# A change to a kernel

A Trainium2 kernel in Tile for eight cores. Each change is traced through the code before it is run; then its result is given, and at the end why.

## The inputs

From the reference program:

~~~python
D_MODEL = 1024
BATCH = 1
SEQ = 128
DEPTH = 2
DEC_BATCH = 1
DEC_SEQ = 512
PAST_LEN = 128
GRID_W = 64
N_MIXERS = 2
N_ATTN_LAYERS = (DEPTH + 1) // 2
N_CHUNK_LAYERS = DEPTH // 2
N_HEADS = 8
Q_RANK = 512
KV_RANK = 256
QK_NOPE = 128
QK_ROPE = 64
QK_DIM = QK_NOPE + QK_ROPE
V_DIM = 128
ATTN_WIDTH = N_HEADS * V_DIM
ATTN_IN = Q_RANK + KV_RANK + QK_ROPE + ATTN_WIDTH
AXIS_ROPE = QK_ROPE // 2
ROPE_THETA = 10000.0
Q_BLOCK = 128
CHUNK = 128
MLP_GROUPS = 8
MLP_WIDTH = 2 * D_MODEL
MLP_IN = 3 * MLP_WIDTH
EPS = 1e-6
kernel_name = 'hybrid_mla_chunkmlp_diffusion_step'
_drawn_inputs = setup_float32
def setup_float32(seed: int = 0) -> dict:
    key = jax.random.key(0)
    ks = jax.random.split(key, 24)
    f32 = jnp.float32
    nrm = lambda k, shape, s: jax.random.normal(k, shape, f32) * s
    gain = lambda k, shape: 1.0 + 0.02 * jax.random.normal(k, shape, f32)
    D = D_MODEL
    return {
        'x_prompt': nrm(ks[0], (BATCH, SEQ, D), 1.0),
        'x_sample': nrm(ks[1], (DEC_BATCH, DEC_SEQ, D), 1.0),
        'cache_ckv': nrm(ks[2], (DEC_BATCH, N_ATTN_LAYERS, PAST_LEN, KV_RANK), 1.0),
        'cache_kpe': nrm(ks[3], (DEC_BATCH, N_ATTN_LAYERS, PAST_LEN, QK_ROPE), 1.0),
        'c': nrm(ks[4], (DEC_BATCH, D), 1.0),
        'c_ctx': nrm(ks[5], (D,), 1.0),
        'norm_g': gain(ks[6], (DEPTH, D)),
        'w_mod': nrm(ks[7], (DEPTH, D, 3 * D), 0.5 * D ** -0.5),
        'b_mod': nrm(ks[8], (DEPTH, 3 * D), 0.02),
        'attn_w_in': nrm(ks[9], (N_ATTN_LAYERS, D, ATTN_IN), D ** -0.5),
        'attn_q_norm_g': gain(ks[10], (N_ATTN_LAYERS, Q_RANK)),
        'attn_kv_norm_g': gain(ks[11], (N_ATTN_LAYERS, KV_RANK)),
        'attn_w_uq': nrm(ks[12], (N_ATTN_LAYERS, Q_RANK, N_HEADS * QK_DIM), Q_RANK ** -0.5),
        'attn_w_ukv': nrm(ks[13], (N_ATTN_LAYERS, KV_RANK, N_HEADS * (QK_NOPE + V_DIM)), KV_RANK ** -0.5),
        'attn_w_o': nrm(ks[14], (N_ATTN_LAYERS, ATTN_WIDTH, D), ATTN_WIDTH ** -0.5),
        'mlp_w_in': nrm(ks[15], (N_CHUNK_LAYERS, D, MLP_IN), D ** -0.5),
        'mlp_v_norm_g': gain(ks[16], (N_CHUNK_LAYERS, MLP_WIDTH)),
        'mlp_v_norm_b': nrm(ks[17], (N_CHUNK_LAYERS, MLP_WIDTH), 0.02),
        'mlp_w_s': nrm(ks[18], (N_CHUNK_LAYERS, MLP_GROUPS, CHUNK, CHUNK), CHUNK ** -0.5),
        'mlp_b_s': 1.0 + nrm(ks[19], (N_CHUNK_LAYERS, MLP_GROUPS, CHUNK), 0.02),
        'mlp_w_o': nrm(ks[20], (N_CHUNK_LAYERS, MLP_WIDTH, D), MLP_WIDTH ** -0.5),
        'final_norm_g': gain(ks[21], (D,)),
    }
def setup_float32(seed=0):
    import zlib
    import numpy as np
    out = dict(_drawn_inputs(seed))
    spreads = {}
    factors = {'cache_ckv': 8.0,
     'cache_kpe': 8.0,
     'norm_g': 2.801,
     'attn_q_norm_g': 8.0,
     'attn_kv_norm_g': 2.824,
     'mlp_v_norm_g': 34.06,
     'mlp_v_norm_b': 31.12,
     'mlp_b_s': 33.128,
     'final_norm_g': 7.346}
    for name, (base, spread) in spreads.items():
        noise = np.random.default_rng([zlib.crc32(name.encode()), seed]).standard_normal(out[name].shape)
        drawn = base * np.exp(spread * noise) if base else spread * noise
        out[name] = __import__('jax').numpy.asarray(drawn.astype(out[name].dtype))
    for name, factor in factors.items():
        out[name] = (out[name] * factor).astype(out[name].dtype)
    return out
def setup_inputs():
    return {k: jnp.asarray(v).astype(jnp.bfloat16) for k, v in setup_float32(0).items()}
~~~

## The kernel

This version passes the check below.

~~~python
import ml_dtypes
import numpy as np
import concourse.bass as bass
from concourse import mybir
from concourse.libnrt import PhysicalAddress, get_dma_mask_from_physical, logical_to_physical_core_id
G = [list(range(8))]
BF = mybir.dt.bfloat16
F32 = mybir.dt.float32
HF = mybir.dt.float16
ACT = mybir.ActivationFunctionType
ALU = mybir.AluOpType
AX = mybir.AxisListType
WIDTHS = (384, 320, 320)
PIECES = [slice(sum(WIDTHS[:q]), sum(WIDTHS[:q + 1])) for q in range(len(WIDTHS))]
EPS = 1e-6
CORES = ("core_a", "core_b", "hbm")
def input_shard_spec():
    return {
        "x_prompt": (None, CORES, None),
        "x_sample": (None, CORES, None),
        "w_mod": (None, None, CORES),
        "b_mod": (None, CORES),
        "attn_w_uq": (None, None, CORES),
        "attn_w_ukv": (None, None, CORES),
        "mlp_v_norm_g": (None, CORES),
        "mlp_v_norm_b": (None, CORES),
        "mlp_w_s": (None, CORES, None, None),
        "mlp_b_s": (None, CORES, None),
    }
def _rope_table():
    inv = 1.0 / (10000.0 ** (np.arange(0, 32, 2, dtype=np.float32) / 32))
    tab = np.zeros((64, 8, 2, 80), np.float32)
    tab[:, :, 0, :16] = 1.0
    for d in range(64):
        e, i = d % 32, d % 16
        for r in range(8):
            pos = np.full(64, r, np.float32) if d < 32 else np.arange(64, dtype=np.float32)
            ang = (pos * inv[i]).astype(np.float32)
            tab[d, r, 0, 16:] = np.cos(ang)
            tab[d, r, 1, 16:] = np.sin(ang) if e < 16 else -np.sin(ang)
    return tab
def _rope_sum():
    f = np.concatenate([np.arange(64), np.arange(64) ^ 16])
    return f[:, None] == f[None, :]
def kernel(tc, ins, outs):
    nc = tc.nc
    with tc.sbuf_pool(name="sb", bufs=1) as sb, tc.sbuf_pool(name="wk", bufs=2) as wk, \
            tc.psum_pool(name="ps", bufs=4) as ps:
        E = mybir.EngineType
        with tc.manual_schedule(engines={E.PE, E.Activation, E.DVE, E.SP}):
            body(tc, nc, ins, outs, sb, wk, ps)
def body(tc, nc, ins, outs, sb, wk, ps):
    def T(shape, dt, name, tag=None):
        return sb.tile(shape, dt, name=name, tag=tag or name)
    def W(shape, dt, name):
        return wk.tile(shape, dt, name=name)
    def W3(shape, dt, name):
        return wk.tile(shape, dt, name=name, bufs=3)
    def P(shape, dt=F32):
        return ps.tile(shape, dt, name="pb", tag="pb")
    def P2(shape, dt=F32):
        return ps2.tile(shape, dt, name="pS", tag="pS")
    def warm(n):
        t = P([128, 512])
        for _ in range(n):
            nc.tensor.matmul(t[:], ones_1[:], wsrc[:])
    def gather(stream, *sends):
        with tc.collective(replica_groups=G, shared_outs=[s[0] for s in sends], sems=len(sends), stream=stream) as cc:
            for r, (dst, src, pattern, mode) in zip(cc.sems, sends):
                n = cc.remote_dma_broadcast_einops(dst, src, remote_sem=r, **{mode: pattern})
                cc.wait_inc(r, n, acquire=[dst])
    mm = nc.tensor.matmul
    V = nc.vector
    A = nc.scalar
    Q = nc.gpsimd
    S = nc.sync
    def after(later, earlier):
        tc.add_manual_dep(later.ins, earlier.ins.name,
                          mybir.DependencyInfo(mybir.DependencyClass.Sync, mybir.DependencyReason.DATA),
                          reason="load order")
        return later
    def rows(w, p=128):
        return w.rearrange("(j p) n -> p j n", p=p)
    tabn = _rope_table()
    bf = ml_dtypes.bfloat16
    cst = np.zeros((128, 256), np.float32)
    cst[:, :128] = np.eye(128)
    cst[:, 128:] = _rope_sum()
    cst_d = nc.inline_tensor(cst.astype(bf), name="cst")
    tab_d = nc.inline_tensor(tabn, name="ropetab")
    taball = tabn[:, :, :, 16:].transpose(0, 2, 1, 3).reshape(64, 2, 512)
    taball_d = nc.inline_tensor(np.ascontiguousarray(taball).astype(np.float16), name="ropeall")
    eps = T([128, 1], F32, "eps")
    V.memset(eps[:], EPS)
    wsrc = T([128, 512], BF, "wsrc")
    V.memset(wsrc[:], 1.0)
    ones_1 = T([128, 128], BF, "ones_1")
    V.memset(ones_1[:], 1.0)
    lnsc = T([128, 1], F32, "lnsc")
    V.memset(lnsc[:], float(-0.5 * np.log(192.0)))
    cond = T([16, 128], BF, "cond")
    cs = T([128, 256], BF, "cs")
    x = T([80, 1024], BF, "x")
    vrA = T([16, 128], BF, "vrA")
    vrM = T([6, 128], BF, "vrM")
    vrB = T([18, 128], BF, "vrB")
    wm0 = T([128, 8, 384], BF, "wm0", "wm")
    win = rows(ins["attn_w_in"][0])
    wc = T([128, 8, 832], BF, "wc", "big13")
    S.dma_start(out=cs[:], in_=cst_d[:])
    A.dma_start(out=cond[8:16, :], in_=ins["c"].rearrange("a (j p) -> (a j) p", p=128))
    S.dma_start(out=cond[0:8, :], in_=ins["c_ctx"].rearrange("(j p) -> j p", p=128))
    A.dma_start(out=x[0:16, :], in_=ins["x_prompt"][0])
    S.dma_start(out=x[16:80, :], in_=ins["x_sample"][0])
    A.dma_start(out=vrM[:], in_=ins["b_mod"].rearrange("l (j p) -> (l j) p", p=128))
    S.dma_start(out=wm0[:], in_=rows(ins["w_mod"][0]))
    A.dma_start(out=vrA[:], in_=ins["norm_g"].rearrange("l (j p) -> (l j) p", p=128))
    A.preload_act_table_set("natural_log_exp_and_others")
    S.dma_start(out=wc[:, :, 512:832], in_=win[:, :, 512:832])
    for r0, n, ap in ((0, 4, ins["attn_q_norm_g"]), (4, 2, ins["attn_kv_norm_g"]), (14, 2, ins["mlp_v_norm_g"]),
                      (16, 2, ins["mlp_v_norm_b"])):
        Q.dma_start(out=vrB[r0:r0 + n, :], in_=ap.rearrange("a (j p) -> (a j) p", p=128))
    Q.dma_start(out=vrB[6:14, :], in_=ins["final_norm_g"].rearrange("(j p) -> j p", p=128))
    pid = S.partition_id()
    cc_t = T([128, 256], BF, "cckv")
    S.dma_start(out=cc_t[:], in_=ins["cache_ckv"][0, 0])
    ck_t = T([128, 64], BF, "ckpe")
    S.dma_start(out=ck_t[:], in_=ins["cache_kpe"][0, 0])
    tab1 = T([64, 2, 80], F32, "tab1")
    S.dma_start(out=tab1[:], in_=tab_d[:, bass.ds(pid, 1), :, :].rearrange("p r a t -> p (r a) t"))
    ident = cs[:, 0:128]
    sel = cs[:, 128:256]
    identh = T([128, 128], HF, "identh")
    ones_q = T([128, 128], BF, "ones_q")
    V.memset(ones_q[:], 1.0 / 512)
    ones_kv = T([128, 128], BF, "ones_kv")
    V.memset(ones_kv[:], 1.0 / 256)
    ones_d = T([128, 128], BF, "ones_d")
    V.memset(ones_d[:], 1.0 / 1024)
    one = T([128, 1], F32, "one")
    V.memset(one[:], 1.0)
    mhalf = T([128, 8], F32, "mhalf")
    V.memset(mhalf[:], -0.5)
    warm(4)
    pc = P([128, 16], BF)
    nc.tensor.transpose(pc[:], cond[:], ident[0:16, 0:16])
    cth = T([128, 16], F32, "cth")
    A.activation(cth[:], pc[:], ACT.Exp, scale=-1.0)
    V.tensor_scalar(cth[:], cth[:], 1.0, None, ALU.add)
    condT = T([128, 2, 8], HF, "condT")
    V.reciprocal(cth[:], cth[:])
    V.tensor_tensor(condT[:].rearrange("p a b -> p (a b)"), pc[:], cth[:], ALU.mult)
    V.tensor_copy(identh[:], ident)
    warm(5)
    xsq = T([80, 1024], BF, "xsq", "x2k")
    xss = T([80, 2], F32, "xss")
    xrs = T([80, 1], F32, "xrs")
    A.activation(xsq[:, 0:512], x[:, 0:512], ACT.Square, accum_out=xss[:, 0:1])
    V.scalar_tensor_tensor(xsq[:, 512:1024], x[:, 512:1024], 1.0, x[:, 512:1024], ALU.mult, ALU.mult, accum_out=xss[:, 1:2])
    V.tensor_scalar(xss[:, 1:2], xss[:, 1:2], 1.0 / 1024, EPS, ALU.mult, ALU.add)
    A.activation(xrs[:], xss[:, 0:1], ACT.Ln, scale=1.0 / 1024, bias=xss[:, 1:2])
    A.activation(xrs[:], xrs[:], ACT.Exp, scale=-0.5)
    xn = T([80, 1024], HF, "xn")
    xn_done = V.tensor_scalar(xn[:], x[:], xrs[:], None, ALU.mult)
    vT = T([128, 40], F32, "vT")
    px = P([128, 8, 80], BF)
    for j in range(8):
        nc.tensor.transpose(px[:, j, :], x[:, j * 128:(j + 1) * 128], ident[0:80, 0:80])
    xT = T([128, 8, 80], F32, "xT")
    A.copy(xT[:], px[:])
    warm(4)
    pvM = P([128, 6], BF)
    nc.tensor.transpose(pvM[:], vrM[:], ident[0:6, 0:6])
    V.tensor_copy(vT[:, 16:22], pvM[:])
    def modulation(w, brow, name, stream):
        pm = P([128, 3, 2])
        for b in range(3):
            for j in range(8):
                mm(pm[:, b, :], w[:, j, b * 128:(b + 1) * 128], condT[:, :, j], start=(j == 0), stop=(j == 7))
        ms = T([128, 3, 2], F32, name + "s")
        last = V.tensor_tensor(ms[:], pm[:], vT[:, brow:brow + 3].unsqueeze(2).broadcast_to([128, 3, 2]), ALU.add)
        M = T([128, 8, 6], F32, name)
        gather(stream, (M[:], ms[:].rearrange("p a b -> p (a b)"), "R p f -> S p R f", "repeat"))
        Mv = M[:].rearrange("p r (b c) -> p (r b) c", c=2)
        return Mv[:, 0:8, :], Mv[:, 8:16, :], Mv[:, 16:24, :], last
    sh0, sc0, g0, m0_sent = modulation(wm0, 16, "M0", "m0")
    pxn = P([128, 8, 80], HF)
    for j in range(8):
        nc.tensor.transpose(pxn[:, j, :], xn[:, j * 128:(j + 1) * 128], identh[0:80, 0:80])
    pvA = P([128, 16], BF)
    nc.tensor.transpose(pvA[:], vrA[:], ident[0:16, 0:16])
    xnT = T([128, 8, 80], HF, "xnT")
    V.tensor_copy(xnT[:], pxn[:])
    V.tensor_copy(vT[:, 0:16], pvA[:])
    after(S.dma_start(out=wc[:, :, 0:512], in_=win[:, :, 0:512]), xn_done)
    wukv = T([128, 2, 256], BF, "wukv")
    S.dma_start(out=wukv[:], in_=rows(ins["attn_w_ukv"][0]))
    wuq = T([128, 4, 256], BF, "wuq")
    V.memset(wuq[:, :, 192:256], 0.0)
    S.dma_start(out=wuq[:, :, 0:192], in_=rows(ins["attn_w_uq"][0]))
    tabq = T([64, 2, 512], HF, "tabq")
    S.dma_start(out=tabq[:], in_=taball_d[:, :, :])
    warm(7)
    A0 = T([128, 8, 2], F32, "A0")
    V.scalar_tensor_tensor(A0[:], sc0, 1.0, vT[:, 0:8].unsqueeze(2).broadcast_to([128, 8, 2]), ALU.add, ALU.mult)
    hT = T([128, 8, 80], HF, "hT")
    def span(c):
        return (0, 16) if c == 0 else (16, 80)
    shp = [128, 8, 16]
    Q.tensor_tensor(hT[:, :, 0:16], xnT[:, :, 0:16], A0[:, :, 0:1].broadcast_to(shp), ALU.mult)
    h_prompt = Q.tensor_tensor(hT[:, :, 0:16], hT[:, :, 0:16], sh0[:, :, 0:1].broadcast_to(shp), ALU.add)
    Yall = T([80, 8 * 1024], BF, "Y")
    Y = [Yall[:, 8 * f.start:8 * f.stop].rearrange("p (r n) -> p r n", r=8) for f in PIECES]
    after(Q.memset(Y[0], 0.0), h_prompt)
    for j in range(8):
        if j in (1, 4, 7):
            A.activation(hT[:, j, 16:80], xnT[:, j, 16:80], ACT.Identity, scale=A0[:, j, 1:2], bias=sh0[:, j, 1:2])
        else:
            V.tensor_scalar(hT[:, j, 16:80], xnT[:, j, 16:80], A0[:, j, 1:2], sh0[:, j, 1:2], ALU.mult, ALU.add)
    qg, kg, fg, vg_, vb_ = 22, 26, 28, 36, 38
    pk = P([128, 3, 80])
    for b in range(3):
        for j in range(8):
            m = 128 if b < 2 else 64
            mm(pk[0:m, b, :], wc[:, j, (4 + b) * 128:(4 + b) * 128 + m], hT[:, j, :], start=(j == 0), stop=(j == 7))
    pvB = P([128, 18], BF)
    nc.tensor.transpose(pvB[:], vrB[:], ident[0:18, 0:18])
    V.tensor_copy(vT[:, 22:40], pvB[:])
    csq = T([128, 6, 80], BF, "csq")
    A.activation(csq[:, 4:6, :], pk[:, 0:2, :], ACT.Square)
    pqs = [P([128, 2, 80]) for _ in range(2)]
    def proj(b):
        for j in range(8):
            mm(pqs[b // 2][:, b % 2, :], wc[:, j, b * 128:(b + 1) * 128], hT[:, j, :], start=(j == 0), stop=(j == 7))
    pst = P([128, 80])
    for b in range(2):
        mm(pst[:], ones_kv[:], csq[:, 4 + b, :], start=(b == 0), stop=(b == 1))
    pcc = P([128, 3, 128], BF)
    nc.tensor.transpose(pcc[:, 0, :], cc_t[:, 0:128], ident)
    nc.tensor.transpose(pcc[:, 1, :], cc_t[:, 128:256], ident)
    nc.tensor.transpose(pcc[0:64, 2, :], ck_t[:], ident)
    warm(2)
    for b in range(4):
        proj(b)
    crk = T([128, 80], F32, "crk")
    A.activation(crk[:], pst[:], ACT.Ln, bias=eps[:])
    A.activation(crk[:], crk[:], ACT.Exp, scale=-0.5)
    cpT = T([128, 3, 128], BF, "cpT")
    A.copy(cpT[:, 0:2, :], pcc[:, 0:2, :])
    A.copy(cpT[0:64, 2, :], pcc[0:64, 2, :])
    csp = T([128, 7, 16], HF, "csp")
    css = T([128, 3, 64], HF, "css")
    for r in range(2):
        V.tensor_tensor(css[64 * r:64 * r + 64, 2, :], pk[0:64, 2, 16:80], tab1[:, r, 16:80], ALU.mult)
    for b in range(2):
        ck_sent = V.scalar_tensor_tensor(css[:, b, :], pk[:, b, 16:80], vT[:, kg + b:kg + b + 1], crk[:, 16:80], ALU.mult, ALU.mult)
    Ck = T([128, 3, 8, 64], HF, "Ck", "Ck")
    gather("ck", (Ck[:], css[:], "R p b t -> S p b R t", "repeat"))
    for r in range(2):
        V.tensor_tensor(csp[64 * r:64 * r + 64, 2, :], pk[0:64, 2, 0:16], tab1[:, r, 0:16], ALU.mult)
    for b in range(2):
        V.scalar_tensor_tensor(csp[:, b, :], pk[:, b, 0:16], vT[:, kg + b:kg + b + 1], crk[:, 0:16], ALU.mult, ALU.mult)
    cqr = T([128, 4, 80], HF, "cqr")
    for k in range(2):
        cq_sent = V.tensor_tensor(cqr[:, 2 * k:2 * k + 2, :], pqs[k][:], vT[:, qg + 2 * k:qg + 2 * k + 2].unsqueeze(2).broadcast_to([128, 2, 80]), ALU.mult)
    Cq = T([128, 4, 8, 64], HF, "Cq")
    for k in range(2):
        b = slice(2 * k, 2 * k + 2)
        gather("cq%d" % k, (Cq[:, b], cqr[:, b, 16:80], "R p b t -> S p b R t", "repeat"))
    for k in range(2):
        A.activation(csq[:, 2 * k:2 * k + 2, :], pqs[k][:], ACT.Square)
    pkp = P([128, 3, 128])
    for j in range(2):
        mm(pkp[:, 0, :], wukv[:, j, 0:128], cpT[:, j, :], start=(j == 0), stop=(j == 1))
    for j in range(2):
        mm(pkp[:, 1, :], cpT[:, j, :], wukv[:, j, 128:256], start=(j == 0), stop=(j == 1))
    mm(pkp[:, 2, :], sel[0:64, :], cpT[0:64, 2, :])
    cKV = T([128, 3, 128], HF, "cKV")
    A.copy(cKV[:], pkp[:])
    warm(1)
    crq = T([128, 80], F32, "crq")
    pst0 = P([128, 80])
    for b in range(4):
        mm(pst0[:], ones_q[:], csq[:, b, :], start=(b == 0), stop=(b == 3))
    A.activation(crq[:], pst0[:], ACT.Ln, bias=eps[:])
    rq_sent = A.activation(crq[:], crq[:], ACT.Exp, scale=-0.5, bias=lnsc[:])
    A.preload_act_table_set("exp_and_others")
    rqrow = T([1, 2, 64], BF, "rqrow")
    V.tensor_copy(rqrow[:, 0, :], crq[0:1, 16:80])
    V.tensor_tensor(rqrow[:, 1, :], crq[0:1, 16:80], rqrow[:, 0, :], ALU.subtract)
    RQ = T([1, 2, 8, 64], BF, "RQ")
    gather("rq", (RQ[:], rqrow[:], "R p a t -> S p a R t", "repeat"))
    cp_sent = V.tensor_tensor(csp[:, 3:7, :], cqr[:, :, 0:16], crq[:, 0:16].unsqueeze(1).broadcast_to([128, 4, 16]), ALU.mult)
    Cp = T([128, 8, 112], HF, "Cp")
    gather("cp", (Cp[:], csp[:].rearrange("p a b -> p (a b)"), "R p f -> S p R f", "repeat"))
    wz = T([128, 8, 1024], BF, "wz", "big16")
    after(S.dma_start(out=wz[:, :, 0:256], in_=win[:, :, 832:1088]), cq_sent)
    after(S.dma_start(out=wz[:, :, 256:512], in_=win[:, :, 1088:1344]), cp_sent)
    wo = T([128, 8, 1024], BF, "wo")
    wod = rows(ins["attn_w_o"][0])
    S.dma_start(out=wz[:, :, 512:1024], in_=win[:, :, 1344:1856])
    wm1 = T([128, 8, 384], BF, "wm1", "wm")
    S.dma_start(out=wm1[:], in_=rows(ins["w_mod"][1]))
    wi = T([128, 8, 768], BF, "wi", "big13")
    wmi = rows(ins["mlp_w_in"][0])
    S.dma_start(out=wo[:, :, 0:512], in_=wod[:, :, 0:512])
    S.dma_start(out=wo[:, :, 512:768], in_=wod[:, :, 512:768])
    sz = T([128, 8, 80], HF, "sz")
    zth = T([128, 8, 80], F32, "zth", "f2560")
    def gate(pz, blocks):
        for i, b in enumerate(blocks):
            for j in range(8):
                mm(pz[:, 80 * i:80 * i + 80], wz[:, j, b * 128:(b + 1) * 128], hT[:, j, :], start=(j == 0), stop=(j == 7))
    def gate_act(pz, blocks):
        n = 80 * len(blocks)
        zv = zth[:, blocks[0]:blocks[-1] + 1, :].rearrange("p a b -> p (a b)")
        A.activation(zv, pz[:, 0:n], ACT.Tanh, scale=0.5)
        return V.scalar_tensor_tensor(sz[:, blocks[0]:blocks[-1] + 1, :].rearrange("p a b -> p (a b)"), zv, 1.0, pz[:, 0:n], ALU.add, ALU.mult)
    def ck(b):
        return Ck[:, b, :, :].rearrange("p r t -> p (r t)")
    knT = T([128, 512], HF, "knT")
    krT = T([128, 512], HF, "krT")
    vS = T([128, 4, 128], HF, "vS")
    pkr = P([128, 512])
    mm(pkr[:], sel, ck(2))
    A.copy(krT[:], pkr[:])
    pkn = P([128, 512])
    for j in range(2):
        mm(pkn[:], wukv[:, j, 0:128], ck(j), start=(j == 0), stop=(j == 1))
    V.tensor_copy(knT[:], pkn[:])
    Qs = T([128, 2, 512], HF, "Qs", "Qs")
    pqr = P([64, 512])
    pqn = P([128, 512])
    for js in (range(2), range(2, 4)):
        for dst, c in ((pqr, slice(128, 192)), (pqn, slice(0, 128))):
            for j in js:
                mm(dst[:], wuq[:, j, c], Cq[:, j, :, :].rearrange("p r t -> p (r t)"), start=(j == 0), stop=(j == 3))
    for h in range(2):
        c = slice(256 * h, 256 * h + 256)
        for r in range(2):
            V.tensor_tensor(Qs[64 * r:64 * r + 64, 1, c], pqr[:, c], tabq[:, r, c], ALU.mult)
        A.copy(Qs[:, 0, c], pqn[:, c])
    Cpv = Cp[:].rearrange("p r (b t) -> p r b t", t=16)
    Cc = T([128, 7, 128], HF, "Cc")
    for b in (0, 1, 2, 3, 4, 5, 6):
        g0_after = Q.tensor_copy(Cc[:, b, :].rearrange("p (r t) -> p r t", t=16), Cpv[:, :, b, :])
    Qc = T([128, 2, 128], HF, "Qc")
    pKV = T([128, 3, 128], HF, "pKV")
    def head_values():
        pvs = P([128, 4, 128])
        for kt in range(4):
            for j in range(2):
                mm(pvs[:, kt, :], ck(j)[:, kt * 128:(kt + 1) * 128], wukv[:, j, 128:256], start=(j == 0), stop=(j == 1))
        return pvs
    def prompt_keys():
        pkr2 = P([128, 3, 128])
        for j in range(2):
            mm(pkr2[:, 0, :], wukv[:, j, 0:128], Cc[:, j, :], start=(j == 0), stop=(j == 1))
        for j in range(2):
            mm(pkr2[:, 1, :], Cc[:, j, :], wukv[:, j, 128:256], start=(j == 0), stop=(j == 1))
        mm(pkr2[:, 2, :], sel, Cc[:, 2, :])
        A.copy(pKV[:], pkr2[:])
    def prompt_query():
        pq2 = P([128, 2, 128])
        for b in range(2):
            for j in range(4):
                mm(pq2[:, b, :], wuq[:, j, 128 * b:128 * b + 128], Cc[:, 3 + j, :], start=(j == 0), stop=(j == 3))
        return pq2
    def qrow(b, q0):
        return Qc[:, b, :] if q0 == 512 else Qs[:, b, q0:q0 + 128]
    G0 = T([128, 8, 80], F32, "G0")
    for c in range(2):
        b, e = span(c)
        g0_after = after(Q.tensor_copy(G0[:, :, b:e], g0[:, :, c:c + 1].broadcast_to([128, 8, e - b])), g0_after)
    for q in range(1, len(Y)):
        after(Q.memset(Y[q], 0.0), g0_after)
    attn_psum = tc.psum_pool(name="ps2", bufs=2)
    ps2 = attn_psum.__enter__()
    osend = T([128, 8, 80], HF, "osend")
    own = (512, knT[:], krT[:])
    old = (128, cKV[:, 0, :], cKV[:, 2, :])
    prm = (128, pKV[:, 0, :], pKV[:, 2, :])
    VS5 = [vS[:, k, :] for k in range(4)] + [cKV[:, 1, :]]
    jobs = [(0, [own, old], VS5), (128, [own, old], VS5), (256, [own, old], VS5), (384, [own, old], VS5),
            (512, [prm], [pKV[:, 1, :]])]
    st = [dict() for _ in jobs]
    def scores(i):
        q0, keys, vts = jobs[i]
        n = 128 * len(vts)
        Sp = P2([128, 640])
        o = 0
        for w, kn, kr in keys:
            mm(Sp[:, o:o + w], qrow(0, q0), kn, start=True, stop=False)
            mm(Sp[:, o:o + w], qrow(1, q0), kr, start=False, stop=True)
            o += w
        st[i].update(n=n, S=Sp)
    def rowmax(i):
        n, Sp = st[i]["n"], st[i]["S"]
        mx = W3([128, 1], F32, "mx")
        V.tensor_reduce(mx[:], Sp[:, 0:n], AX.X, ALU.max, negate=True)
        if i:
            total(i - 1)
        nm = W3([128, 1], F32, "nm")
        V.tensor_tensor(nm[:], mx[:], rq[:, i:i + 1], ALU.mult)
        st[i]["nm"] = nm
    def expo(i):
        n, Sp, nm = (st[i][k] for k in ("n", "S", "nm"))
        pe = W3([128, 640], HF, "pexp")
        sm = W3([128, 1], F32, "sm")
        A.activation(pe[:, 0:n], Sp[:, 0:n], ACT.Exp, scale=rq[:, i:i + 1], bias=nm[:], accum_out=sm[:])
        st[i].update(pe=pe, sm=sm)
    def total(i):
        rc = W([128, 1], F32, "rc")
        V.reciprocal(rc[:], st[i]["sm"][:])
        st[i]["rc"] = rc
    def weights(i):
        n, pe = st[i]["n"], st[i]["pe"]
        if "rc" not in st[i]:
            total(i)
        rc = st[i]["rc"]
        pn = W([128, 640], HF, "pnorm")
        V.tensor_scalar(pn[:, 0:n], pe[:, 0:n], rc[:], None, ALU.mult)
        st[i]["pn"] = pn
    def turn(i):
        n, pn = st[i]["n"], st[i]["pn"]
        pt = P([128, 640], HF)
        for k in range(n // 128):
            nc.tensor.transpose(pt[:, k * 128:(k + 1) * 128], pn[:, k * 128:(k + 1) * 128], identh[:])
        st[i]["pt"] = pt
    def turned(i):
        n, pt = st[i]["n"], st[i]["pt"]
        pts = W([128, 640], HF, "pts")
        A.copy(pts[:, 0:n], pt[:, 0:n])
        st[i]["pts"] = pts
    def values(i):
        q0, keys, vts = jobs[i]
        pts = st[i]["pts"]
        po = P([128, 128])
        for k, vt in enumerate(vts):
            mm(po[:], vt, pts[:, k * 128:(k + 1) * 128], start=(k == 0), stop=(k == len(vts) - 1))
        st[i]["po"] = po
    def out(i):
        q0, po = jobs[i][0], st[i]["po"]
        if q0 == 512:
            return V.tensor_scalar(osend[:, :, 0:16], po[:].rearrange("p (r t) -> p r t", t=16), 0.5, None, ALU.mult)
        qt = q0 // 128
        return V.tensor_scalar(osend[:, 2 * qt:2 * qt + 2, 16:80], po[:].rearrange("p (r t) -> p r t", t=64), 0.5, None, ALU.mult)
    scores(0)
    prq = P([128, 4])
    RQv = RQ[:].rearrange("p a r t -> p a (r t)")
    for i in range(4):
        for a in range(2):
            mm(prq[:, i:i + 1], RQv[:, a, 128 * i:128 * i + 128], ones_1[0:1, 0:1], start=(a == 0), stop=(a == 1))
    rq = T([128, 5], F32, "rq")
    V.memset(rq[:, 4:5], 1.0)
    A.copy(rq[:, 0:4], prq[:])
    rowmax(0)
    prompt_keys()
    expo(0)
    scores(1)
    rowmax(1)
    pvs = head_values()
    A.copy(vS[:], pvs[:])
    expo(1)
    pq2 = prompt_query()
    weights(0)
    V.tensor_copy(Qc[:], pq2[:])
    scores(2)
    rowmax(2)
    turn(0)
    turned(0)
    expo(2)
    weights(1)
    scores(3)
    rowmax(3)
    pza = P([128, 320])
    gate(pza, (0, 1))
    turn(1)
    turned(1)
    weights(2)
    expo(3)
    values(0)
    out(0)
    gate(pza[:, 160:320], (2, 3))
    turn(2)
    turned(2)
    scores(4)
    rowmax(4)
    values(1)
    weights(3)
    expo(4)
    out(1)
    pzb = P2([128, 160])
    gate(pzb, (4, 5))
    turn(3)
    turned(3)
    values(2)
    weights(4)
    out(2)
    turn(4)
    turned(4)
    values(3)
    out(3)
    values(4)
    out(4)
    Or = T([128, 8, 80], HF, "Or")
    gather("o", (Or[:], osend[:], "R p S f -> S p R f", "rearrange"))
    o_near = gate_act(pza, (0, 1, 2, 3))
    gate_act(pzb, (4, 5))
    pzc = P2([128, 160])
    gate(pzc, (6, 7))
    gate_act(pzc, (6, 7))
    A.preload_act_table_set("natural_log_exp_and_others")
    attn_psum.__exit__(None, None, None)
    late_psum = tc.psum_pool(name="ps3", bufs=1)
    ps3 = late_psum.__enter__()
    sh1, sc1, g1, m1_sent = modulation(wm1, 19, "M1", "m1")
    warm(4)
    for h, near in ((0, o_near), (1, m1_sent)):
        b = slice(4 * h, 4 * h + 4)
        after(S.dma_start(out=wo[:, b, 768:1024], in_=wod[:, b, 768:1024]), near)
    S.dma_start(out=wi[:, 0:4, 0:256], in_=wmi[:, 0:4, bass.ds(pid * 256 + 2048, 256)])
    S.dma_start(out=wi[:, 4:8, 0:256], in_=wmi[:, 4:8, bass.ds(pid * 256 + 2048, 256)])
    pck = P([128, 3, 128], HF)
    for b in range(3):
        nc.tensor.transpose(pck[:, b, :], Cc[:, b, :], identh[:])
    cko = T([128, 320], BF, "cko")
    A.copy(cko[:], pck[:].rearrange("p a b -> p (a b)")[:, 0:320])
    go = T([128, 8, 80], HF, "go")
    for h in (slice(0, 6), slice(6, 8)):
        V.tensor_tensor(go[:, h, :], Or[:, h, :], sz[:, h, :], ALU.mult)
    x1 = T([128, 8, 80], F32, "x1")
    x1q = T([128, 8, 80], BF, "x1q")
    pst1 = ps3.tile([128, 80], F32, name="st", tag="st")
    A1 = T([128, 8, 2], F32, "A1")
    shb = T([128, 8], BF, "shb")
    shw = T([1, 256], BF, "shw")
    xs = T([128, 8, 64], BF, "xs")
    X0 = T([128, 4, 8, 64], BF, "X0", "Cq")
    X1 = T([128, 4, 8, 64], BF, "X1", "Ck")
    X = (X0, X1)
    def exchange_x(pr):
        b = slice(2 * pr % 4, 2 * pr % 4 + 2)
        gather("x%d" % pr, (X[pr // 2][:, b], xs[:, 2 * pr:2 * pr + 2, :], "R p b t -> S p b R t", "repeat"))
    def scaled(pr):
        if pr in (0, 3):
            bl = slice(2 * pr, 2 * pr + 2)
            sent = V.tensor_tensor(xs[:, bl, :], x1[:, bl, 16:80], A1[:, bl, 1:2].broadcast_to([128, 2, 64]), ALU.mult)
        else:
            for b in (2 * pr, 2 * pr + 1):
                sent = A.activation(xs[:, b, :], x1[:, b, 16:80], ACT.Copy, scale=A1[:, b, 1:2])
        exchange_x(pr)
        return sent
    def square(pr):
        bl = slice(2 * pr, 2 * pr + 2)
        A.activation(x1q[:, bl, :], x1[:, bl, :], ACT.Square)
    def stat(prs):
        for pr in prs:
            for k in (2 * pr, 2 * pr + 1):
                mm(pst1[:], ones_d[:], x1q[:, k, :], start=(k == 0), stop=(k == 7))
    xs_sent = []
    for pr in range(4):
        pm = P([128, 2, 80])
        bl = slice(2 * pr, 2 * pr + 2)
        for b in range(2):
            for k in range(8):
                mm(pm[:, b, :], wo[:, k, (2 * pr + b) * 128:(2 * pr + b + 1) * 128], go[:, k, :], start=(k == 0), stop=(k == 7))
        t = W([128, 2, 80], F32, "gated")
        V.tensor_tensor(t[:], pm[:], G0[:, bl, :], ALU.mult)
        if pr == 0:
            V.scalar_tensor_tensor(A1[:], sc1, 1.0, vT[:, 8:16].unsqueeze(2).broadcast_to([128, 8, 2]), ALU.add, ALU.mult)
        V.tensor_tensor(x1[:, bl, :], t[:], xT[:, bl, :], ALU.add)
        if pr == 1:
            V.tensor_copy(shb[:], sh1[:, :, 1])
        xs_sent.append(scaled(pr))
        square(pr)
    psh = P([1, 256])
    for j in range(8):
        mm(psh[:], shb[:, j:j + 1], wi[:, j, 0:256], start=(j == 0), stop=(j == 7))
    V.tensor_copy(shw[:], psh[:])
    def xsm(j):
        return X[j // 4][:, j % 4, :, :].rearrange("p r t -> p (r t)")
    pvv = [P([128, 256]) for _ in range(4)]
    def v_part(q, cis):
        for ci in cis:
            for j in (2 * q, 2 * q + 1):
                mm(pvv[ci][:], xsm(j)[:, ci * 128:(ci + 1) * 128], wi[:, j, 0:256], start=(j == 0), stop=False)
    v_part(0, range(2))
    stat(range(4))
    v_part(0, range(2, 4))
    ws = T([128, 128], BF, "ws")
    S.dma_start(out=ws[:], in_=ins["mlp_w_s"][0, 0])
    wo2 = T([128, 16, 1024], BF, "wo2")
    wo2d = rows(ins["mlp_w_o"][0])
    bs = T([1, 128], BF, "bs")
    S.dma_start(out=bs[:], in_=ins["mlp_b_s"][0])
    xa = T([128, 8, 16], F32, "xa")
    V.tensor_tensor(xa[:], x1[:, :, 0:16], A1[:, :, 0:1].broadcast_to([128, 8, 16]), ALU.mult)
    lnr = T([128, 80], F32, "lnr")
    rs1 = T([128, 80], F32, "rs1")
    RB8 = T([128, 8, 64], F32, "RB", "Qs")
    RB = RB8[:].rearrange("p r t -> p (r t)")
    rsr = T([1, 64], F32, "rsr")
    rsrow = T([1, 3, 64], BF, "rsrow")
    A.activation(lnr[:], pst1[:], ACT.Ln, bias=eps[:])
    A.activation(rsr[:], lnr[0:1, 16:80], ACT.Exp, scale=-0.5)
    A.activation(rsrow[:, 2, :], lnr[0:1, 16:80], ACT.Exp, scale=0.5)
    A.activation(rs1[:], lnr[:], ACT.Exp, scale=-0.5)
    A.preload_act_table_set("gelu_apprx_tanh_and_others")
    V.tensor_copy(rsrow[:, 0, :], rsr[:])
    rs_sent = V.tensor_tensor(rsrow[:, 1, :], rsr[:], rsrow[:, 0, :], ALU.subtract)
    RS = T([1, 3, 8, 64], BF, "RS")
    gather("rs", (RS[:], rsrow[:], "R p a t -> S p a R t", "repeat"))
    RSt = RS[:].rearrange("p a r t -> p a (r t)")
    hsp = T([128, 8, 16], BF, "hsp")
    Hp = T([128, 8, 128], BF, "Hp")
    V.tensor_tensor(xa[:], xa[:], rs1[:, 0:16].unsqueeze(1).broadcast_to([128, 8, 16]), ALU.mult)
    h_sent = V.tensor_tensor(hsp[:], xa[:], sh1[:, :, 0:1].broadcast_to([128, 8, 16]), ALU.add)
    gather("hp", (Hp[:], hsp[:].rearrange("p a b -> p (a b)"), "R p f -> S p R f", "repeat"))
    gather("rb", (RB8[:], rs1[:, 16:80], "R p f -> S p R f", "repeat"))
    Hpv = Hp[:].rearrange("p r (b t) -> p r b t", t=16)
    Hc = T([128, 8, 128], BF, "Hc")
    for b, near in ((slice(0, 4), xs_sent[1]), (slice(4, 8), h_sent)):
        after(S.dma_start(out=wi[:, b, 256:512], in_=wmi[:, b, bass.ds(pid * 256, 256)]), near)
    S.dma_start(out=wi[:, :, 512:768], in_=wmi[:, :, bass.ds(pid * 256 + 4096, 256)])
    S.dma_start(out=wo2[:, 0:2, :], in_=wo2d[:, 0:2, :])
    def PC(shape):
        return late2.tile(shape, F32, name="pc", tag="pc")
    late2_psum = tc.psum_pool(name="ps4", bufs=2)
    late2 = late2_psum.__enter__()
    def shift_columns(k):
        pb = ps3.tile([128, 2], F32, name="st", tag="st")
        for b in range(2):
            for j in range(8):
                mm(pb[:, b:b + 1], wi[:, j, 256 * k + 128 * b:256 * k + 128 * b + 128], shb[:, j:j + 1], start=(j == 0), stop=(j == 7))
        t = T([128, 2], F32, "shc%d" % k)
        V.tensor_copy(t[:], pb[:])
        return t
    vg = T([128, 5, 256], F32, "vg", "wm")
    vst = T([128, 5, 6], F32, "vst")
    for q in range(1, 4):
        v_part(q, range(4))
    pws = ps3.tile([128, 128], BF, name="py", tag="py")
    nc.tensor.transpose(pws[:], ws[:], ident)
    wsT = T([128, 128], BF, "wsT")
    prc = ps3.tile([128, 4], F32, name="st", tag="st")
    rcol = T([128, 4], F32, "rcol")
    for ci in range(4):
        for a in range(2):
            mm(prc[:, ci:ci + 1], RSt[:, a, ci * 128:(ci + 1) * 128], ones_1[0:1, 0:1], start=(a == 0), stop=(a == 1))
    for j in range(8):
        (Q.tensor_copy if j in (2, 5, 7) else V.tensor_copy)(Hc[:, j, :].rearrange("p (r t) -> p r t", t=16), Hpv[:, :, j, :])
    V.tensor_copy(rcol[:], prc[:])
    V.tensor_copy(wsT[:], pws[:])
    def vstat(ci):
        return V.bn_stats(vst[:, ci, :], vg[:, ci, :])
    for ci in range(4):
        mm(pvv[ci][:], RSt[:, 2, ci * 128:(ci + 1) * 128], shw[:], start=False, stop=True)
        A.activation(vg[:, ci, :], pvv[ci][:], ACT.Gelu_apprx_tanh, scale=rcol[:, ci:ci + 1])
        stat = vstat(ci)
        if ci == 1:
            stat_near = stat
    pv4 = PC([128, 256])
    for j in range(8):
        mm(pv4[:], Hc[:, j, :], wi[:, j, 0:256], start=(j == 0), stop=(j == 7))
    A.activation(vg[:, 4, :], pv4[:], ACT.Gelu_apprx_tanh)
    v_sent = vstat(4)
    VS = T([128, 8, 5, 6], F32, "VS")
    gather("v", (VS[:].rearrange("p r c s -> p r (c s)"), vst[:].rearrange("p c s -> p (c s)"), "R p f -> S p R f", "repeat"))
    after(S.dma_start(out=wo2[:, 15, 512:1024], in_=wo2d[:, 15, 512:1024]), stat_near)
    after(S.dma_start(out=wo2[:, 2:4, :], in_=wo2d[:, 2:4, :]), v_sent)
    for k in range(2, 7):
        S.dma_start(out=wo2[:, 2 * k:2 * k + 2, :], in_=wo2d[:, 2 * k:2 * k + 2, :])
    S.dma_start(out=wo2[:, 14, :], in_=wo2d[:, 14, :])
    S.dma_start(out=wo2[:, 15, 0:512], in_=wo2d[:, 15, 0:512])
    parts = ((0, 512), (512, 128))
    def PY(shape):
        return ps3.tile(shape, F32, name="py", tag="py")
    def branch(k, blk, part, pool=P):
        o, n = parts[part]
        pu = pool([128, n])
        c = 256 * k + blk * 128
        for j in range(8):
            mm(pu[:], wi[:, j, c:c + 128], Hc[:, j, :] if part else xsm(j), start=(j == 0), stop=(j == 7))
        return pu
    def normed(pu):
        t = W([128, 512], F32, "normed")
        V.tensor_tensor(t[:], pu[:], RB, ALU.mult)
        return t
    def act(dst, func, pu, sh, blk, part):
        if part:
            A.activation(dst, pu[:], func)
        else:
            A.activation(dst, normed(pu)[:], func, bias=sh[:, blk:blk + 1])
    us = T([128, 2, 640], BF, "us")
    zg = T([128, 2, 640], BF, "zg")
    su = T([128, 2, 640], BF, "su")
    gs = T([128, 2, 8, 80], BF, "gs")
    def cols(t, blk, part):
        o, n = parts[part]
        return t[:, blk, o:o + n]
    u00 = branch(1, 0, 0, PY)
    smv = T([128, 5, 2], F32, "smv")
    for ci in range(5):
        V.bn_aggr(smv[:, ci, :], VS[:, :, ci, :])
    vrs = T([128, 5], F32, "vrs")
    V.tensor_scalar(vrs[:], smv[:, :, 1], EPS, None, ALU.add)
    Q.tensor_tensor(vrs[:], vrs[:], mhalf[:, 0:5], ALU.pow)
    pw1 = P([128, 256])
    mm(pw1[:, 0:128], ones_1[:], wsT[:])
    mm(pw1[:, 128:256], ones_1[0:1, :], bs[:])
    bsb = T([128, 128], F32, "bsb")
    V.tensor_copy(bsb[:], pw1[:, 128:256])
    cdp = T([128, 2, 128], F32, "cdp")
    for k in range(2):
        V.scalar_tensor_tensor(cdp[:, k, :], pw1[:, 0:128], vT[:, vb_ + k:vb_ + k + 1], bsb[:], ALU.mult, ALU.add)
    shu = shift_columns(1)
    n00 = normed(u00)
    nb = T([128, 5], F32, "nb")
    vn = T([128, 5, 256], BF, "vn", "sQ")
    def norms():
        V.scalar_tensor_tensor(nb[:], smv[:, :, 0], -1.0, vrs[:], ALU.mult, ALU.mult)
        for ci in range(5):
            if ci in (1, 3):
                A.activation(vn[:, ci, :], vg[:, ci, :], ACT.Identity, scale=vrs[:, ci:ci + 1], bias=nb[:, ci:ci + 1])
            else:
                V.tensor_scalar(vn[:, ci, :], vg[:, ci, :], smv[:, ci, 0:1], vrs[:, ci:ci + 1], ALU.subtract, ALU.mult)
    def spatial(blk, pool):
        for part in range(2):
            o, n = parts[part]
            c0, nch = o // 128, n // 128
            psg = pool([128, nch, 128])
            for i in range(nch):
                mm(psg[:, i, :], vn[:, c0 + i, blk * 128:(blk + 1) * 128], wsT[:])
            s2 = W([128, 4, 128], BF, "s2")
            V.scalar_tensor_tensor(s2[:, 0:nch, :], psg[:], vT[:, vg_ + blk:vg_ + blk + 1],
                                   cdp[:, blk:blk + 1, :].broadcast_to([128, nch, 128]), ALU.mult, ALU.add)
            V.tensor_tensor(cols(su, blk, part), s2[:, 0:nch, :].rearrange("p a b -> p (a b)"), cols(us, blk, part), ALU.mult)
    def product(eng, blk, part):
        t = 16 if part else 64
        dst = gs[:, blk, :, 0:16] if part else gs[:, blk, :, 16:80]
        return eng.tensor_tensor(dst, cols(su, blk, part).rearrange("p (r t) -> p r t", t=t),
                        cols(zg, blk, part).rearrange("p (r t) -> p r t", t=t), ALU.mult)
    def zact(blk, part, pz):
        act(cols(zg, blk, part), ACT.Silu, pz, shz, blk, part)
    norms()
    A.activation(cols(us, 0, 0), n00[:], ACT.Gelu_apprx_tanh, bias=shu[:, 0:1])
    act(cols(us, 0, 1), ACT.Gelu_apprx_tanh, branch(1, 0, 1), shu, 0, 1)
    act(cols(us, 1, 0), ACT.Gelu_apprx_tanh, branch(1, 1, 0), shu, 1, 0)
    act(cols(us, 1, 1), ACT.Gelu_apprx_tanh, branch(1, 1, 1), shu, 1, 1)
    spatial(0, PC)
    A.preload_act_table_set("silu_and_others")
    shz = shift_columns(2)
    spatial(1, P)
    zact(0, 0, branch(2, 0, 0))
    zact(0, 1, branch(2, 0, 1, PC))
    Gr = T([128, 2, 8, 80], BF, "Gr")
    z10 = [P([128, 256]) for _ in range(2)]
    for h in range(2):
        for j in range(8):
            mm(z10[h][:], wi[:, j, 640:768], xsm(j)[:, 256 * h:256 * h + 256], start=(j == 0), stop=(j == 7))
    z11 = branch(2, 1, 1, PY)
    for h in range(2):
        c = slice(256 * h, 256 * h + 256)
        t = W([128, 512], F32, "normed")
        V.tensor_tensor(t[:, c], z10[h][:], RB[:, c], ALU.mult)
        A.activation(zg[:, 1, c], t[:, c], ACT.Silu, bias=shz[:, 1:2])
        if h == 0:
            product(V, 0, 0)
            product(V, 0, 1)
            gather("g0", (Gr[:, 0], gs[:, 0], "R p S t -> S p R t", "rearrange"))
    zact(1, 1, z11)
    for h in range(2):
        c = slice(256 * h, 256 * h + 256)
        V.tensor_tensor(gs[:, 1, 4 * h:4 * h + 4, 16:80], su[:, 1, c].rearrange("p (r t) -> p r t", t=64),
                        zg[:, 1, c].rearrange("p (r t) -> p r t", t=64), ALU.mult)
    g_sent = product(V, 1, 1)
    A.preload_act_table_set("natural_log_exp_and_others")
    after(S.dma_start(out=outs[2][0, 0], in_=cko[:, 0:256]), g_sent)
    S.dma_start(out=outs[3][0, 0], in_=cko[:, 256:320])
    gather("g1", (Gr[:, 1], gs[:, 1], "R p S t -> S p R t", "rearrange"))
    x2 = T([128, 8, 80], F32, "x2", "xT")
    x2q = T([128, 8, 80], BF, "x2q", "x1q")
    x2g = T([128, 8, 80], BF, "x2g")
    pst2 = ps3.tile([80, 1], F32, name="st", tag="st")
    pys = [ps3.tile([80, 4, 128], BF, name="py", tag="py"), late2.tile([80, 4, 128], BF, name="pc", tag="pc")]
    warm(6)
    def fin(blk, first, last):
        nc.tensor.transpose(pys[blk // 4][:, blk % 4, :], x2g[:, blk, :], ident)
        mm(pst2[:], x2q[:, blk, :], ones_d[:, 0:1], start=first, stop=last)
    def each2(blk):
        A.activation(x2q[:, blk, :], x2[:, blk, :], ACT.Square)
        if blk < 7:
            A.activation(x2g[:, blk, :], x2[:, blk, :], ACT.Copy, scale=vT[:, fg + blk:fg + blk + 1])
        else:
            V.tensor_scalar(x2g[:, blk, :], x2[:, blk, :], vT[:, fg + blk:fg + blk + 1], None, ALU.mult)
        for k in {4: (0,), 5: (1, 2), 6: (3, 4), 7: (5, 6, 7)}.get(blk, ()):
            fin(k, k == 0, k == 7)
    def half(pm, blk, b):
        for k in range(8):
            mm(pm[:], wo2[:, 2 * k + b, blk * 128:(blk + 1) * 128], Gr[:, b, k, :], start=(b == 0 and k == 0), stop=(b == 1 and k == 7))
    ahead = [P([128, 80]) for _ in range(4)]
    for blk in range(4):
        half(ahead[blk], blk, 0)
    for blk in range(8):
        if blk < 4:
            pm = ahead[blk]
        else:
            pm = P([128, 80])
            half(pm, blk, 0)
        half(pm, blk, 1)
        for c in (1, 0):
            b, e = span(c)
            V.scalar_tensor_tensor(x2[:, blk, b:e], pm[:, b:e], g1[:, blk, c:c + 1], x1[:, blk, b:e], ALU.mult, ALU.add)
        each2(blk)
    rs2 = T([80, 1], F32, "rs2")
    A.activation(rs2[:], pst2[:], ACT.Ln, bias=eps[0:80, :])
    A.activation(rs2[:], rs2[:], ACT.Exp, scale=-0.5)
    ys = T([80, 2, 512], BF, "ys", "x2k")
    pyv = [t[:].rearrange("p a b -> p (a b)") for t in pys]
    A.activation(ys[:, 0, :], pyv[0], ACT.Copy, scale=rs2[:])
    V.tensor_scalar(ys[:, 1, :], pyv[1], rs2[:], None, ALU.mult)
    to_root(tc, Y, ys[:].rearrange("p a b -> p (a b)"))
    S.dma_start(out=outs[1][0, 0:64, :], in_=ys[16:80].rearrange("p a b -> p (a b)"))
    A.dma_start(out=outs[0][0, 0:16, :], in_=ys[0:16].rearrange("p a b -> p (a b)"))
    for q, f in enumerate(PIECES):
        (A if q % 2 else S).dma_start(out=outs[1][0].rearrange("(r i) n -> i r n", i=64)[:, 1:8, f], in_=Y[q][16:80, 1:8])
    for q, f in enumerate(PIECES):
        (A if q % 2 else S).dma_start(out=outs[0][0].rearrange("(r i) n -> i r n", i=16)[:, 1:8, f], in_=Y[q][0:16, 1:8])
    late2_psum.__exit__(None, None, None)
    late_psum.__exit__(None, None, None)
def to_root(tc, dst, src):
    def phys(arm, rank):
        return logical_to_physical_core_id(arm.logical - arm.logical % 8 + rank, arm.node_id_4, trn_type="TRN2")
    with tc.collective(replica_groups=G, shared_outs=dst, sems=len(dst), stream="y") as cc:
        for arm in tc.SwitchCoreId([mybir.EngineType.Pool], n=256):
            rank = arm.logical % 8
            root = phys(arm, 0)
            pa = PhysicalAddress.from_phys(root)
            for q, f in enumerate(PIECES):
                cc.remote_dma(dst[q][:, rank, :], src[:, f], remote_sem=cc.sems[q], pid=pa.pnc, routing_id=pa.rid,
                              dma_engine_mask=get_dma_mask_from_physical(int(arm) % 128, root))
            if rank == 0:
                total = sum(bin(get_dma_mask_from_physical(phys(arm, r), root)).count("1") for r in range(8))
                for q in range(len(dst)):
                    cc.wait_inc(cc.sems[q], total, acquire=[dst[q]])
~~~

## The check

Each version is built for the chip and then run in the instruction-level simulator with its race detector on. The run must end, and the outputs must be finite and agree with the reference within bounds. A version can fail by a data race, a semaphore race, a deadlock, NaN or inf, wrong values, a read of memory that it has not written, or a refusal by the build. The simulator fills memory that was never written with NaN and refuses most reads of bytes that still belong to an earlier tile. Tile gives a tile its slot at its first write; tiles of one tag take their slots in the order in which the code first writes them, while other ready work may be reordered; a deadlock over slots is found when the kernel is built. The race detector takes semaphore waits and drains, with what follows from them, as order. Queue order serves between TensorE's matmuls and transposes, except in the row-tile case below; on another engine it does not order a compute instruction's write after an earlier compute instruction's read, whatever the distance. It also counts as data races, when nothing orders them, two engines on one PSUM bank and 32-partition quadrant, reads included; two matmuls from different row tiles of one tiling mode into one bank and quadrant; and two Pool instructions in which different Q7 cores both read or both write the same 16 partitions, the cores being counted from each operand's start partition. A wait on an engine's compute instruction covers its earlier compute instructions. Most reads of SBUF or PSUM bytes last written under another tensor's name are refused, padding included.

## Change 1, to the kernel above

~~~diff
--- before.py
+++ after.py
@@ -304,7 +304,7 @@
     wi = T([128, 8, 768], BF, "wi", "big13")
     wmi = rows(ins["mlp_w_in"][0])
     S.dma_start(out=wo[:, :, 0:512], in_=wod[:, :, 0:512])
-    S.dma_start(out=wo[:, :, 512:768], in_=wod[:, :, 512:768])
+    S.dma_start(out=wo[:, 0:4, 512:768], in_=wod[:, 0:4, 512:768])
     sz = T([128, 8, 80], HF, "sz")
     zth = T([128, 8, 80], F32, "zth", "f2560")
     def gate(pz, blocks):
@@ -516,6 +516,7 @@
     ps3 = late_psum.__enter__()
     sh1, sc1, g1, m1_sent = modulation(wm1, 19, "M1", "m1")
     warm(4)
+    after(S.dma_start(out=wo[:, 4:8, 512:768], in_=wod[:, 4:8, 512:768]), o_near)
     for h, near in ((0, o_near), (1, m1_sent)):
         b = slice(4 * h, 4 * h + 4)
         after(S.dma_start(out=wo[:, b, 768:1024], in_=wod[:, b, 768:1024]), near)
@@ -574,10 +575,6 @@
             V.tensor_copy(shb[:], sh1[:, :, 1])
         xs_sent.append(scaled(pr))
         square(pr)
-    psh = P([1, 256])
-    for j in range(8):
-        mm(psh[:], shb[:, j:j + 1], wi[:, j, 0:256], start=(j == 0), stop=(j == 7))
-    V.tensor_copy(shw[:], psh[:])
     def xsm(j):
         return X[j // 4][:, j % 4, :, :].rearrange("p r t -> p (r t)")
     pvv = [P([128, 256]) for _ in range(4)]
@@ -638,7 +635,12 @@
         return t
     vg = T([128, 5, 256], F32, "vg", "wm")
     vst = T([128, 5, 6], F32, "vst")
-    for q in range(1, 4):
+    v_part(1, range(4))
+    psh = PC([1, 256])
+    for j in range(8):
+        mm(psh[:], shb[:, j:j + 1], wi[:, j, 0:256], start=(j == 0), stop=(j == 7))
+    V.tensor_copy(shw[:], psh[:])
+    for q in range(2, 4):
         v_part(q, range(4))
     pws = ps3.tile([128, 128], BF, name="py", tag="py")
     nc.tensor.transpose(pws[:], ws[:], ident)
~~~

### Trace

1. The diff, hunk by hunk.
- Hunk 1: the early load of `wo[:, :, 512:768]` shrinks to blocks `0:4`. It is an SP DMA into SBUF tile `wo` (bf16, 8 x 1024 per partition).
- Hunk 2: a new SP DMA fills `wo[:, 4:8, 512:768]`, with an `after` edge on `o_near`, ahead of the 768:1024 loads.
- Hunk 3: removes the `psh` matmuls and the `shw` copy from their place after the output-projection loop. `psh` had come from `P`, tag `pb`, 4 slots.
- Hunk 4: splits `range(1, 4)` into 1 and 2..3, and puts `psh` between them, from `PC`, tag `pc`, 2 slots.

2. Hunk 1: is `wo` still fully written? Early writes are columns 0:512 on all blocks and 512:768 on blocks 0..3; the new one adds 512:768 on blocks 4..7; the `h` loop adds 768:1024 on blocks 0..3 and 4..7. Their union is 8 x 1024 with no overlap. The source `wod[:, 4:8, 512:768]` has shape [128, 4, 256], equal to the destination.

3. Hunk 2, first reads. `mm(pm[:, b, :], wo[:, k, (2 * pr + b) * 128:...]` reads columns 0:256 at pr=0, 256:512 at pr=1, 512:768 at pr=2 with k=0..7, and 768:1024 at pr=3. The new DMA stands in the code before the whole loop, so the reads at pr=2, k=4..7 are later accesses to bytes this tile wrote, and Tile makes the matmul wait for the DMA.

4. Can the new edge block SP for ever? `o_near = gate_act(pza, (0, 1, 2, 3))` is a DVE instruction that needs `zth` and `pza`, hence `wz` and `hT`. The `wz` loads precede on SP, and `wm1` for `modulation` does too. Nothing before `o_near` reads `wo` blocks 4..7 or `wi`. The next SP entry already waits for the same `o_near`. SP therefore moves on.

5. Hunk 3, what went with the block. `shw` has one reader, `mm(pvv[ci][:], RSt[:, 2, ...], shw[:], start=False, stop=True)`. The new `V.tensor_copy(shw[:], psh[:])` stands earlier in the code than that loop, so the read is still of written bytes. `shb` is written at pr=1, and `wi[:, j, 0:256]` is loaded before the loop; both precede the new place.

6. `pb` slots: the four `pm` tiles take the four slots, and now `pvv[0..3]` follow directly. Each needs its slot's `pm` released by `V.tensor_tensor(t[:], pm[:], G0...)`, which is earlier on DVE. The four `pvv` tiles stay open until their Gelu reads. Had `psh` stayed in `P` at its new place it would have been a fifth tile with `pvv` all unfinished; `PC` avoids that.

7. Does `PC` exist there and have space? `late2 = late2_psum.__enter__()` comes before `shift_columns`, hence before `psh`. Banks: `pb` 4, `st` 1, `py` 1, `pc` 2, totalling 8. `psh` [1, 256] fp32 is 1024 bytes, within one bank.

8. The `pc` sequence: psh, pv4, spatial(0) part 0, part 1, branch(2,0,1), the second `pys`. Slots in rotation are 0, 1, 0, 1, 0, 1. The third tile needs `psh` released by the `shw` copy, long before; the fourth needs `pv4` read by Gelu, before `vstat(4)`; the fifth and sixth need the two DVE reads in `spatial(0)`. All those readers precede the writers in the code. The banks formerly under `pS` were last read in `gate_act(pzc, (6, 7))`, before the pool exit.

9. Is there a wait cycle through DVE? DVE now stops at the `shw` copy until PE finishes `v_part(1)` and eight `psh` matmuls. `v_part(1)` reads X0 blocks 2, 3 from gather `x1`, whose `xs` comes from ScalarE inside the pr loop on every core. The DVE work that feeds `rs` and `hp` (`rs_sent`, `h_sent`) comes before the copy. The copies into `Hc`, `rcol` and `wsT` follow it, and nothing in `v_part(1)` needs them. No cycle forms within a core or across cores.

10. Accumulation: does `psh` with `start=(j == 0)` disturb the open `pvv` sums? The Trainium skill's PSUM page says the clear covers only the bank of the output on the quadrants written. `psh` has its own `pc` bank, so the bits of `pvv` survive. `v_part` still runs q=0,1,2,3 with the start at j=0 only. The DVE copy reads just partition 0, columns 0:256, all written, while PE goes on into `pvv` banks; no bank is shared.

11. Operands: the stationary `shb[:, j:j+1]` is [128, 1], the moving one [128, 256], giving [1, 256] as before. DVE reads one PSUM input and writes bf16 into SBUF, which is legal.

12. Weighing: no fault was found. The riskiest access is the copy of `psh` in its new bank, with DVE stalled on a gather; step 9 closes it, because `xs_sent.append(scaled(pr))` precedes it on all cores. The late `wo` piece is closed by its place before the pr loop. The forecast is a pass.

Verdict before the run: it passes the check (chance of passing: 94 in 100).

### Result

The version passed the check.

## Why change 1 passed

A near version deadlocked:

~~~text
concourse.bass_interp.DeadlockException: Deadlock detected!
Tile pb_1006 (needed by I-1007, InstMatmult from kernel.py::641) is waiting for a slot of tag 'pb' (without tag= or offset=, a tile's tag is its name) of pool 'ps' (bufs=4); all of that tag's slots are held by pb_929, pb_930, pb_931, pb_932.
If the tiles on a line above must be live at the same time, raise bufs= for their tag or give some of them another tag.
Core 0, ins I-1008, InstMatmult from kernel.py::641 deadlocked waiting for instruction I-1007, InstMatmult from kernel.py::641 to start in instruction I-1008
[cut]
~~~

From that version to this one:

~~~diff
--- before.py
+++ after.py
@@ -637,5 +637,5 @@
     vst = T([128, 5, 6], F32, "vst")
     v_part(1, range(4))
-    psh = P([1, 256])
+    psh = PC([1, 256])
     for j in range(8):
         mm(psh[:], shb[:, j:j + 1], wi[:, j, 0:256], start=(j == 0), stop=(j == 7))
~~~

The risky place is the new position of `psh`. By then `pvv = [P([128, 256]) for _ in range(4)]` has all four `pb` slots, and `v_part` has begun sums that stay open. A `pvv` tile is freed only after its Gelu read, and that read follows `mm(pvv[ci][:], RSt[:, 2, ...], shw[:], start=False, stop=True)`, which needs `shw`, which is copied from `psh`.

In the near version `psh = P([1, 256])` asked for a fifth `pb` slot. The message says that pb_1006, first written by I-1007, waits while pb_929 to pb_932 hold every slot; these four, numbered in a row, are the `pvv` tiles, the last four `pb` tiles written before `psh`. Their release depends on the very `psh` that waits: a cycle found when Tile builds.

`psh = PC([1, 256])` takes one of two `pc` slots from a pool already open, and `pv4`, the first `pc` tile before the change, is now the second. `psh` is released by `V.tensor_copy(shw[:], psh[:])`, which needs nothing later. The rule of slots comes from the message and the code.

The delayed `wo` piece is loaded in the code before the output-projection loop reads it, so Tile makes those matmuls wait for it.

The trace in hindsight. The forecast was right, and step 6 decided it: it named the fifth `pb` tile beside four unfinished `pvv` tiles, which the near run showed as a deadlock. Recounted: the `pc` tiles are psh, pv4, two of `spatial(0)`, one of `branch(2, 0, 1, PC)` and the second of `pys`, six in two slots; the banks are 4 + 1 + 1 + 2 = 8; the `wo` pieces cover 8 x 1024 once. The pass settles the doubts of steps 4 and 9 about a wait cycle in the simulator; the chip was not run.

To carry over. When a PSUM tile's first write moves into a stretch where other tiles of its tag hold open accumulations, count the live tiles against `bufs`, and check whether any of them can be freed only after the moved tile's result is used.
